# A change to a kernel

A Trainium2 kernel in raw Bass. Each change is traced through the code before it is run; then its result is given, and at the end why.

## The inputs

From the reference program:

~~~python
D_MODEL = 1024
BATCH = 1
SEQ = 512
DEPTH = 1
DEC_BATCH = 8
DEC_SEQ = 1
PAST_LEN = 2048
PAGE_SIZE = 128
EPS = 1e-6
POOL_WINDOWS = (2, 4, 8, 16)
N_POOL_GROUPS = len(POOL_WINDOWS)
D_POOL = D_MODEL
POOL_GROUP = D_POOL // N_POOL_GROUPS
POOL_HIST = max(POOL_WINDOWS) - 1
ATT_GROUPS = ((128, 1), (512, 4), (2048, 16))
N_ATT_GROUPS = len(ATT_GROUPS)
N_SLOTS = 8
HEAD_DIM = 64
N_HEADS = N_ATT_GROUPS * N_SLOTS
D_ATT = N_HEADS * HEAD_DIM
D_ATT_OUT = N_SLOTS * HEAD_DIM
D_FF = 2816
CONV_W = 3
D_IN = D_POOL + 3 * D_ATT + 2 * D_MODEL
IN_SPLITS = (D_POOL, D_POOL + D_ATT, D_POOL + 2 * D_ATT, D_POOL + 3 * D_ATT, D_POOL + 3 * D_ATT + D_MODEL)
kernel_name = 'hybrid_pool_dilated_attn_convffn_step'
_drawn_inputs = setup_inputs
def setup_inputs(seed: int = 0) -> dict:
    key = jax.random.key(seed)
    ks = jax.random.split(key, 28)
    f32 = jnp.float32
    def nrm(k, shape, s=1.0):
        return jax.random.normal(k, shape, f32) * s
    def gain(k):
        return 1.0 + nrm(k, (DEPTH, D_MODEL), 0.05)
    L = [min(win, PAST_LEN) for win, _ in ATT_GROUPS]
    return {
        'x_prompt': nrm(ks[0], (BATCH, SEQ, D_MODEL)),
        'x_sample': nrm(ks[1], (DEC_BATCH, DEC_SEQ, D_MODEL)),
        'c_prompt': nrm(ks[2], (BATCH, D_MODEL)),
        'c_sample': nrm(ks[3], (DEC_BATCH, D_MODEL)),
        'cache_k_w128': nrm(ks[4], (DEPTH, DEC_BATCH, L[0], N_SLOTS, HEAD_DIM)),
        'cache_v_w128': nrm(ks[5], (DEPTH, DEC_BATCH, L[0], N_SLOTS, HEAD_DIM)),
        'cache_k_w512': nrm(ks[6], (DEPTH, DEC_BATCH, L[1], N_SLOTS, HEAD_DIM)),
        'cache_v_w512': nrm(ks[7], (DEPTH, DEC_BATCH, L[1], N_SLOTS, HEAD_DIM)),
        'cache_k_w2048': nrm(ks[8], (DEPTH, DEC_BATCH, L[2], N_SLOTS, HEAD_DIM)),
        'cache_v_w2048': nrm(ks[9], (DEPTH, DEC_BATCH, L[2], N_SLOTS, HEAD_DIM)),
        'state_pool': nrm(ks[10], (DEPTH, DEC_BATCH, POOL_HIST, D_POOL)),
        'state_conv': nrm(ks[11], (DEPTH, DEC_BATCH, CONV_W - 1, 2 * D_FF)),
        'w_ada': nrm(ks[12], (DEPTH, D_MODEL, 6 * D_MODEL), 0.5 * D_MODEL ** -0.5),
        'b_ada': nrm(ks[13], (DEPTH, 6 * D_MODEL), 0.01),
        'g_pre_mix': gain(ks[14]),
        'g_post_mix': gain(ks[15]),
        'g_pre_ffn': gain(ks[16]),
        'g_post_ffn': gain(ks[17]),
        'w_in': nrm(ks[18], (DEPTH, D_MODEL, D_IN), D_MODEL ** -0.5),
        'w_pool_map': nrm(ks[19], (DEPTH, N_POOL_GROUPS, POOL_GROUP, POOL_GROUP), POOL_GROUP ** -0.5),
        'pool_scale': 1.0 + nrm(ks[20], (DEPTH, D_POOL), 0.1),
        'w_proj_pool': nrm(ks[21], (DEPTH, D_POOL, D_MODEL), D_POOL ** -0.5),
        'w_proj_att': nrm(ks[22], (DEPTH, D_ATT_OUT, D_MODEL), D_ATT_OUT ** -0.5),
        'w_out': nrm(ks[23], (DEPTH, D_MODEL, D_MODEL), D_MODEL ** -0.5),
        'w_up': nrm(ks[24], (DEPTH, D_MODEL, 2 * D_FF), D_MODEL ** -0.5),
        'w_conv': nrm(ks[25], (DEPTH, CONV_W, 2 * D_FF), CONV_W ** -0.5),
        'b_conv': nrm(ks[26], (DEPTH, 2 * D_FF), 0.01),
        'w_down': nrm(ks[27], (DEPTH, D_FF, D_MODEL), D_FF ** -0.5),
    }
def setup_inputs(seed=0):
    import zlib
    import numpy as np
    out = dict(_drawn_inputs(seed))
    spreads = {}
    factors = {'b_ada': 3.604, 'g_post_mix': 4.027, 'g_post_ffn': 4.133, 'b_conv': 8.0}
    for name, (base, spread) in spreads.items():
        noise = np.random.default_rng([zlib.crc32(name.encode()), seed]).standard_normal(out[name].shape)
        drawn = base * np.exp(spread * noise) if base else spread * noise
        out[name] = jnp.asarray(drawn.astype(out[name].dtype))
    for name, factor in factors.items():
        out[name] = (out[name] * factor).astype(out[name].dtype)
    return out
~~~

## The kernel

This version passes the check below. Parts that the changes do not touch are left out, as marked.

~~~python
from contextlib import ExitStack
import concourse.bass as bass
from concourse import mybir
F32 = mybir.dt.float32
F32R = mybir.dt.float32r
BF16 = mybir.dt.bfloat16
ALU = mybir.AluOpType
ACT = mybir.ActivationFunctionType
AX_X = mybir.AxisListType.X
P = 128
D = 1024
KT = D // P
TP = 512
NB = 8
TC = TP + NB
HALF = TC // 2
NS, HD = 8, 64
DA = NS * HD
DILS = (1, 4, 16)
NG = len(DILS)
WINS = tuple(P * d for d in DILS)
PAIRS = NS // 2
NR = 4
POOL_HIST = 15
FF = 2816
FT = FF // P
EPS = 1e-6
NEG = -1e30
BIG = 3e38
NADA = 6 * KT
MC = NB + 1
PROMPT = NB
BLK = 8
RAW = 4
UW = BLK * P
TAIL = POOL_HIST + NB
PRW = 32 - NS + NB * 32
CONV_TAIL = 2 + NB
NU = 15
STEPS = 8
TURN = [
# ... lines 42 to 47 left out
NA = 1
ADA = [0, 4, 1, 5, 2, 6, 3, 7] + list(range(8, 24))
SADA = 8
OADA = SADA + PAIRS * NA
LATE = (24 - OADA) // 2
UNITS = (
# ... lines 54 to 57 left out
N = {u: n for n, u in enumerate(UNITS)}
MID = [("map", 0), ("map", 1)] + [("pp", q) for q in range(8)] + [("pa", q) for q in range(4)]
SUMS = (
# ... lines 61 to 64 left out
SUM = {s: i for i, s in enumerate(SUMS)}
PLACE = {0: 0, 1: 1, 2: 2}
# ... lines 67 to 73 left out
LAST = {n: max(m for m in PLACE if m < n and PLACE[m] == PLACE[n]) for n in PLACE if any(PLACE[m] == PLACE[n] for m in PLACE if m < n)}
LAST_ROWS = [(0, slice(0, D // 2)), (0, slice(D // 2, D)), (1, slice(0, D)), (2, slice(0, D)), (3, slice(0, D // 2)), (3, slice(D // 2, D))]
SPLITS = sorted(PLACE)
SPLIT = {n: i for i, n in enumerate(SPLITS)}
def tiles(x):
    return x.rearrange("(k p) n -> p k n", p=P)
def unit_cols(n):
    return 6 * P if UNITS[n][0] == "down" and UNITS[n][2] == 2 else UW
def program(nc, ins, outs):
# ... lines 83 to 85 left out
    scratch = nc.dram_tensor("sample_qkv", (3 * NG, NB, DA), F32, kind="Internal").ap()
    with ExitStack() as ctx:
        def sem(name):
            return ctx.enter_context(nc.semaphore(name))
        def psum(name, shape):
            return ctx.enter_context(nc.psum_tensor(name, shape, F32))
        top = [2048]
        def region(nbytes):
            at = top[0]
            top[0] = at + (nbytes + 31) // 32 * 32
            assert top[0] <= 229344, top[0]
            return at
        def put(name, shape, dt, at):
            return nc.alloc_sbuf_tensor_at(name, [P, *shape], dt, offset=at)
        def new(name, shape, dt=F32):
            n = 2 if dt == BF16 else 4
            for s in shape:
                n *= s
            return put(name, shape, dt, region(n))
        FULL = KT * TC * 4
# ... lines 106 to 133 left out
        AW = KT * 2 * P * 4
# ... lines 135 to 142 left out
        def ada_slot(s):
            return ada_raw[s if s < SADA else 2 if s == SADA else 8 + s % 2 if s < OADA else 10 + (s - OADA) % 8]
# ... lines 145 to 149 left out
        S = new("S", [2, 2, 256])
        PT = new("PT", [2, 512])
# ... lines 152 to 165 left out
        a_m, a_f, gg_m, gg_f = (new(n, [KT, MC]) for n in ("a_m", "a_f", "gg_m", "gg_f"))
        ident, ones = new("ident", [P]), new("ones", [1])
        smpT = new("smpT", [PAIRS, 9, NB])
        u_tail = new("u_tail", [KT, TAIL])
# ... lines 170 to 212 left out
        hu_rows = put("hu_rows", [CONV_TAIL, P], F32, r_cv)
        acc = [psum("acc0", [P, 2, 512]), psum("acc1", [P, 2, 512])]
        psS = psum("psS", [P, 1024])
        psT = psum("psT", [P, 1024])
        psA, psM, psE = psS[:, 256:512], psS[:, 896:896 + 2 * MC], psS[:, 928:992]
        psO = psT[:, 512:768]
        psA_first, psM_first = [psA, psS[:, 512:768]], [psS[:, 896 + 2 * MC * i:896 + 2 * MC * (i + 1)] for i in range(2)]
        psR = acc[0][:, 0, 400:400 + 4 + NB]
        psA_late = [psS[:, 512 * (c % 2):512 * (c % 2) + 512] if c < LATE - 1 else psT[:, 512:1024] for c in range(LATE)]
        psM_late = [psT[:, 4 * MC * (c % 2):4 * MC * (c % 2 + 1)] for c in range(LATE)]
        accv = [a[:, :, 0:HALF] for a in acc]
        psX, psN = psT[:, 512:1024], [psS[:, 512:1024], psT[:, 0:512]]
        rs_p, rs_s1 = psT[:, 0:TP], psT[:, TP:TP + NB]
        rs_s = nrm[:, 5, 4:].unsqueeze(1).to_broadcast([P, KT, NB])
        def halves(x):
            return x.rearrange("p (a b) -> p a b", a=2)
        def by_class(x):
            return x.rearrange("p (r a i) -> p a i r", r=NR, a=2)
        def in_time(x):
            return x.rearrange("p a (i r) -> p a i r", r=NR)
        def blk(x, i):
            return x[:, i * P:(i + 1) * P]
        def cls(x, r):
            return x[:, r * (TC // NR):r * (TC // NR) + P]
# ... lines 237 to 240 left out
        ada_done, ada_rowed, folded, ada_out = sem("ada_done"), sem("ada_rowed"), sem("folded"), sem("ada_out")
# ... lines 242 to 284 left out
        def done(eng, u):
            eng.wait_ge(unit_done, N[u] + 1)
        def evacuated(eng, s):
            eng.wait_ge(acc_free[SUM[s] % 2], SUM[s] // 2 + 1)
        @block.sync
        def _(sp):
            def unit(u, src):
                n = N[u]
                if n >= RAW and n - RAW in SPLIT:
                    sp.wait_ge(lo_ready, SPLIT[n - RAW] + 1)
                elif n >= RAW:
                    sp.wait_ge(unit_done, n - RAW + 1)
                sp.dma_start(raw[:, n % RAW, 0:unit_cols(n)].rearrange("p (k n) -> p k n", n=src.shape[-1]), src).then_inc(raw_full[n % RAW], 16)
            def block_of(w, at, cols=P):
                return tiles(w)[:, :, at:at + cols]
# ... lines 300 to 320 left out
            def shifted(g, kv):
                j, n = ((4, 1016), (16, 1022), (89, 736))[g]
                a = caches[g][kv][0].rearrange("b l s d -> b (l s d)")[:, DA:]
                o = outs["new"][g][kv][1][0].rearrange("b l s d -> b (l s d)")[:, 0:(WINS[g] - 1) * DA]
                return tuple(x.rearrange("b (e j n) -> b e j n", e=16, n=n) for x in (o, a)), j
            def copy(g, j):
                for kv in range(2):
                    (o, a), _ = shifted(g, kv)
                    sp.dma_start(o[:, :, j:j + 1, :], a[:, :, j:j + 1, :]).then_inc(copy_done, 16)
            def rows_of(p, g, kv):
                o = outs["new"][g][kv][0][0, 0].rearrange("t s d -> t (s d)")[:, (p + PAIRS) * P - DA:(p + PAIRS + 1) * P - DA]
                return o.rearrange("(i r) c -> i r c", r=NR) if g else o
            def store_v(p, g):
                sp.wait_ge(v_nat, p * NG + g + 1)
                sp.dma_start(rows_of(p, g, 1), vN[:, g, :, :] if g else vN[:, 0, 3, :]).then_inc(v_out[g], 16)
            def store_k(p, g):
                i = p * NG + g
                sp.wait_ge(k_nat, i + 1)
                sp.dma_start(rows_of(p, g, 0), kN[:, i % 2, :, :] if g else kN[:, i % 2, 0, :]).then_inc(k_out[i % 2], 16)
# ... lines 340 to 352 left out
            def pair_unit(n):
                _, p, k = UNITS[n]
                if k < 9:
                    g, part = divmod(k, 3)
                    at = p * P + (D + part * NG * DA + g * DA)
                elif k < 11:
                    at = p * 2 * P + (k - 9) * P
                else:
                    at = p * 2 * P + (D + 3 * NG * DA + (k - 11) // 2 * D + (k - 11) % 2 * P)
                unit(UNITS[n], block_of(w_in, at))
# ... lines 363 to 369 left out
            def cached(i, kv):
                g, h = divmod(i, 2)
                return caches[g][kv][0, 4 * h:4 * h + 4].rearrange("b (i e) s d -> i b e (s d)", e=DILS[g])[:, :, 0, :]
            def load_k(i):
                if i < 2:
                    sp.wait_ge(ada_done, OADA - 1 + i)
                if i == 2:
                    done(sp, ("map", 0, 0))
                if i >= 4:
                    sp.wait_ge(score_sum, i - 3)
                sp.dma_start(kS[i][:, :, :], cached(i, 0)).then_inc(kS_full[i % 4], 16)
            def load_v(i):
                if i < 2:
                    sp.wait_ge(prod_done, i + 3)
                else:
                    sp.wait_ge(score_sum, i + 1)
                sp.dma_start(vS[i][:, :, :], cached(i, 1)).then_inc(vS_full, 16)
# ... lines 387 to 421 left out
            def proj_pool(i):
                unit(("pp", i, 0), block_of(ins["w_proj_pool"][0], i * P))
            def proj_att(i):
                unit(("pa", i, 0), tiles(ins["w_proj_att"][0])[:, :, i * 2 * P:(i + 1) * 2 * P])
# ... lines 426 to 525 left out
        def _(pool):
            n = [0]
            def step(ins_):
                n[0] += 1
                ins_.then_inc(pool_step, 1)
                pool.wait_ge(pool_step, n[0])
            step(pool.memset(ident[:, :], 0.0))
            step(pool.memset(ones[:, :], 1.0))
            step(pool.memset(eps[:, :], EPS))
            pool.affine_select(out=ident[:, :], in_=ident[:, :], compare_op=ALU.not_equal, fill=1.0, base=0,
                               pattern=[[-1, P]], channel_multiplier=1).then_inc(pool_k, 1)
            step(pool.memset(mask[:, :, :], 0.0))
# ... lines 538 to 592 left out
        def _(act):
            def split(n):
                if n not in SPLIT:
                    return
                act.wait_ge(raw_full[n % RAW], 16 * (n // RAW + 1))
                if n in LAST:
                    act.wait_ge(unit_done, LAST[n] + 1)
                if n == 2:
                    act.wait_ge(ada_done, SADA - 1)
                act.activation(w_hi[PLACE[n]][:, 0:unit_cols(n)], raw[:, n % RAW, 0:unit_cols(n)], ACT.Copy).then_inc(hi_ready, 1)
            def free(s):
                return acc_free[SUM[s] % 2]
            def of(s):
                return accv[SUM[s] % 2]
            act.wait_ge(c_loaded, 32)
            act.activation(c_tanh[0:MC, :], c_rows[0:MC, :], ACT.Tanh, scale=0.5).then_inc(c_tanhed, 1)
            act.wait_ge(silu_turned, 1)
            act.activation(siluT[:, 0:KT * MC].rearrange("p (k c) -> p k c", k=KT), acc[1][:, 0, 0:KT * MC].rearrange("p (k c) -> p k c", k=KT),
                           ACT.Copy, scale=0.5).then_inc(silu_out, 1)
            for i in range(8):
# ... lines 613 to 615 left out
            act.wait_ge(xs_turned, 1)
            act.activation(xsT[:, :, :], acc[0][:, 1, 256:256 + KT * NB].rearrange("p (a b) -> p a b", a=KT), ACT.Copy).then_inc(xs_out, 1)
            act.wait_ge(vec_turned, 1)
            act.activation(vec[:, :], acc[1][:, 1, 0:3 * 88], ACT.Copy).then_inc(vec_out, 1)
            def root(n):
                c = slice(0, 5 if n == 1 else 4 + NB)
                act.wait_ge(mean_ready, n)
                act.activation(nrm[:, 1, c], nrm[:, 0, c], ACT.Sqrt).then_inc(std_ready, 1)
# ... lines 624 to 636 left out
            def turned_weights(p, j):
                t = p * STEPS + j
                act.wait_ge(turned, t + 1)
                if t >= 2:
                    act.wait_ge(valued, t // 2)
                src, dst = (x.rearrange("p (h c n) -> p h c n", h=2, c=2)[:, :, 1 if j == 0 else 0:2, :] for x in (psT[:, 0:512], PT[:, t % 2, :]))
                act.activation(dst, src, ACT.Copy).then_inc(copied, 1)
            def exps(p, i):
                for j in (2 * i, 2 * i + 1):
                    t, lo = p * STEPS + j, P if j == 0 else 0
                    for h in range(2):
                        act.wait_ge(maxed, 2 * t + h + 1)
                        act.activation(S[:, t % 2, h, lo:], S[:, t % 2, h, lo:], ACT.Exp, bias=stat[:, j // 4, 0, h, j % 4:j % 4 + 1], scale=-1.0,
                                       accum_out=stat[:, j // 4, 1, h, j % 4:j % 4 + 1]).then_inc(expd, 1)
            def weights(p):
                act.wait_ge(gap_ready, p + 1)
                act.activation(wgt[:, :, :, :], gap[:, :, :, :], ACT.Exp).then_inc(wgt_ready, 1)
            def joined(p):
                act.wait_ge(o_joined, p + 1)
                act.activation(o_hi[:, p, 0:TP], oU[:, 0, :], ACT.Copy).then_inc(o_hid, 1)
# ... lines 657 to 691 left out
            for pos, (what, m) in enumerate(MID):
                u = (what, m, 0)
                if pos == 1:
                    weights(PAIRS - 1)
                    act.wait_ge(rows_turned, 1)
                    act.activation(smp_rows[0:3 * NG * NB, :], psS[0:3 * NG * NB, 0:DA], ACT.Copy).then_inc(smp_ready, 1)
                    act.wait_ge(smp_ready, 1)
                    act.dma_start(scratch.rearrange("m b n -> (m b) n"), smp_rows[0:3 * NG * NB, :]).then_inc(smp_stored, 16)
# ... lines 700 to 715 left out
                def merged_hi(i):
                    act.wait_ge(merged, i + 1)
                    act.activation(act_hi[:, i, :], tha[:, i, :], ACT.Copy).then_inc(act_ready, 1)
# ... lines 719 to 734 left out
            def late_evac(c):
                act.wait_ge(ada_done, OADA + 2 * c + 2)
                act.wait_ge(folded, OADA + 2 * c)
                act.activation(ada_rows[:, :, :, :].rearrange("p s a b -> p (s a b)"), psA_late[c], ACT.Copy).then_inc(ada_rowed, 2)
            def taken(s, m, n, gg, b, scale):
                if m >= 2:
                    act.wait_ge(ssqd, 7 * (n // 8) + m - 1)
                act.activation(halves(sq[:, m % 2, :]), of(s), ACT.Square, scale=scale).then_inc(squared, 1)
                if m >= 2:
                    act.wait_ge(mix_turned, n - 1)
                act.activation(halves(b[:, m % 2, :]), of(s), ACT.Identity, scale=gg[:, m, PROMPT:MC]).then_inc(mix_out, 1)
            def last_rows(n, dst):
                act.wait_ge(mix_turned, n)
                act.activation(dst[:, :, 7 * P:], psX.rearrange("p (a b) -> p a b", a=4), ACT.Copy).then_inc(rows_out, 1)
# ... lines 749 to 821 left out
            for m in range(8):
# ... lines 823 to 830 left out
                if m == 5:
                    act.wait_ge(hu_turned, 1)
                    act.activation(hu_rows[0:2 * FT, 0:8, :].rearrange("p a b -> p (a b)"), psS[0:2 * FT, :], ACT.Copy).then_inc(hu_rowed, 1)
                    act.wait_ge(hu_turned, 2)
                    act.activation(hu_rows[0:2 * FT, 8:CONV_TAIL, :].rearrange("p a b -> p (a b)"), psT[0:2 * FT, 0:2 * P], ACT.Copy).then_inc(hu_rowed, 1)
            root(4)
            last_rows(16, ffn_rows)
            act.wait_ge(ys_turned, 1)
            act.activation(ys_rows[0:NB, :], psS[0:NB, :], ACT.Copy).then_inc(ys_ready, 1)
        @block.vector
        def _(dve):
            n = [0]
            def mark(ins_):
                n[0] += 1
                ins_.then_inc(dve_step, 1)
                return n[0]
            def mine():
                dve.wait_ge(dve_step, n[0])
            def split(n):
                if n not in SPLIT:
                    return
                dve.wait_ge(hi_ready, SPLIT[n] + 1)
                cols = unit_cols(n)
                if n in LAST:
                    dve.wait_ge(unit_done, LAST[n] + 1)
                dve.tensor_tensor(w_lo[PLACE[n]][:, 0:cols], raw[:, n % RAW, 0:cols], w_hi[PLACE[n]][:, 0:cols].bitcast(F32), ALU.subtract).then_inc(lo_ready, 1)
            def free(s):
                return acc_free[SUM[s] % 2]
            def of(s):
                return accv[SUM[s] % 2]
            def ada_evac(s):
                dve.wait_ge(ada_done, s + 1)
                if s >= 2:
                    dve.wait_ge(folded, s - 1)
                dve.tensor_copy(ada_rows[:, s % 2, :, :].rearrange("p a b -> p (a b)"), psA_first[s % 2] if s < SADA else psA).then_inc(ada_rowed, 1)
            def modulation(s):
                dve.wait_ge(folded, (s | 1) + 1 if s < SADA else s + 1)
                t0 = 2 * ADA[s]
                dve.tensor_tensor(mod[:, t0:t0 + 2, :], (psM_first[s % 2] if s < SADA else psM).rearrange("p (a b) -> p a b", b=MC), vec[:, t0:t0 + 2].unsqueeze(2).to_broadcast([P, 2, MC]),
                                  ALU.add).then_inc(ada_out, 1)
            def gains(dst, k0, nk, scale0, g0, plus):
                v = vec[:, g0 + k0:g0 + k0 + nk].unsqueeze(2).to_broadcast([P, nk, MC])
                return dve.scalar_tensor_tensor(dst[:, k0:k0 + nk, :], mod[:, scale0 + k0:scale0 + k0 + nk, :], plus, v, ALU.add, ALU.mult)
# ... lines 874 to 876 left out
            dve.wait_ge(pool_k, 1)
            dve.tensor_reduce(fold4[:, :], ident[:, :].rearrange("p (j c) -> p c j", j=4)[:, 0:MC, :], AX_X, ALU.add)
            bs, b2 = slice(0, NB * NS), slice(NB * NS, P)
            for r in (bs, b2):
                dve.tensor_reduce(own_head[r, :], ident[r, r].rearrange("p (b h) -> p h b", h=NS), AX_X, ALU.add)
                ins_ = dve.tensor_reduce(own_sample[r, :], ident[r, r].rearrange("p (b h) -> p b h", h=NS), AX_X, ALU.add)
            ins_.then_inc(masks_ready, 1)
            mark(dve.tensor_reduce(ind4[:, 0, :], ident[:, :].rearrange("p (a b) -> p b a", b=4), AX_X, ALU.add))
            mine()
            mark(dve.tensor_scalar(ind4[:, 1, :], ind4[:, 0, :], -NEG, NEG, ALU.mult, ALU.add))
            mine()
            mark(dve.tensor_copy(near[:, :].rearrange("p (i r) -> p i r", r=NR), ident[:, :].unsqueeze(2).to_broadcast([P, P, NR])))
            dve.wait_ge(pool_k, 2)
            m3 = mask[:, 3, :].rearrange("p (a b) -> p a b", b=4)
# ... lines 891 to 927 left out
            def lo_of(u, k, base):
                dve.wait_ge(act_ready, base + k + 1)
                mine()
                dve.tensor_tensor(act_lo[:, k, 0:TP], u, act_hi[:, k, 0:TP].bitcast(F32), ALU.subtract).then_inc(act_split, 1)
            def normed(k):
                dve.tensor_tensor(uT[:, k, 0:TP], xT[:, k, :], rs_p, ALU.mult).then_inc(xr_ready, 1)
            def modulated(k):
                dve.wait_ge(xr_ready, k + 1)
                mark(dve.tensor_scalar(xT[:, k, :], uT[:, k, 0:TP], a_m[:, k, PROMPT:MC], mod[:, k, PROMPT:MC], ALU.mult, ALU.add))
# ... lines 937 to 979 left out
            def scored_steps(p, i):
                dve.wait_ge(scored, p * STEPS // 2 + i + 1)
                if p or i:
                    dve.wait_ge(turned, p * STEPS + 2 * i)
                dve.memset(seed[:, 11:12], 0.0)
                for j in (2 * i, 2 * i + 1):
                    t, lo = p * STEPS + j, P if j == 0 else 0
                    m = mask[:, 2 * (j // 4):2 * (j // 4) + 2, :].rearrange("p a b -> p (a b)")
                    for h in range(2):
                        at = 512 * h + 256 * (j % 2)
                        dve.tensor_tensor_reduce(S[:, t % 2, h, lo:], psS[:, at + lo:at + 256], m[:, lo:], -1.0, BIG, ALU.add, ALU.min,
                                                 stat[:, j // 4, 0, h, j % 4:j % 4 + 1]).then_inc(maxed, 1)
            def take_values(p, i):
                dve.wait_ge(valued, p * STEPS // 2 + i + 1)
                dve.tensor_copy(oU[:, i // 2, 2 * P * (i % 2):2 * P * (i % 2) + 2 * P], psO).then_inc(o_taken, 1)
# ... lines 995 to 1015 left out
            def join(p):
                in_order = lambda x: x.rearrange("p (r i) -> p i r", r=NR)
                timed = lambda x: x.rearrange("p (i r) -> p i r", r=NR)
                dve.wait_ge(share_spread, p + 1)
                dve.wait_ge(o_taken, (p + 1) * STEPS // 2)
                mark(dve.tensor_tensor(oU[:, 0, :], oU[:, 0, :], psT[:, 0:TP], ALU.mult))
                mark(dve.tensor_tensor(in_order(oU[:, 1, :]), in_order(oU[:, 1, :]), timed(psT[:, TP:2 * TP]), ALU.mult))
                mine()
                dve.tensor_tensor(timed(oU[:, 0, :]), timed(oU[:, 0, :]), in_order(oU[:, 1, :]), ALU.add).then_inc(o_joined, 1)
                dve.wait_ge(o_hid, p + 1)
                dve.tensor_tensor(o_lo[:, p, 0:TP], oU[:, 0, :], o_hi[:, p, 0:TP].bitcast(F32), ALU.subtract).then_inc(o_lod, 1)
# ... lines 1027 to 1066 left out
            def sample_scores(i):
                g, h = divmod(i, 2)
                dve.wait_ge(prod_done, i + 1)
                if i == 0:
                    dve.wait_ge(o_lod, PAIRS)
                src = kS[i][:, :, :].rearrange("p b (s d) -> p b s d", d=HD)
                dve.tensor_reduce(sall[:, g, 4 * h:4 * h + 4, :], src, AX_X, ALU.add).then_inc(score_sum, 1)
# ... lines 1074 to 1098 left out
            def merge_lo(i):
                dve.wait_ge(act_ready, 8 + i + 1)
                dve.tensor_tensor(act_lo[:, i, :], tha[:, i, :], act_hi[:, i, :].bitcast(F32), ALU.subtract).then_inc(merged_split, 1)
# ... lines 1102 to 1163 left out
            def sample_conv():
                dve.wait_ge(conv_turned, 1)
                for j in range(2):
                    src = psS[:, 512 * j:512 * j + NB * 2 * FT].rearrange("p (b m) -> p b m", b=NB)
                    w = vec[:, 88 + 44 * j:132 + 44 * j].unsqueeze(1).to_broadcast([P, NB, 2 * FT])
                    dve.tensor_tensor(cst[:, j, :].rearrange("p (b m) -> p b m", b=NB), src, w, ALU.mult).then_inc(conv_used, 1)
                dve.wait_ge(conv_used, 2)
                dve.tensor_tensor(hsc[:, :, :].rearrange("p b m -> p (b m)"), cst[:, 0, :], cst[:, 1, :], ALU.add).then_inc(hsc_ready, 1)
            def add_square(n, base, m):
                if m == 7:
                    return
                dve.wait_ge(squared, n + 1)
                if m:
                    dve.wait_ge(ssqd, base + m)
                dve.tensor_tensor(ssq[:, :], ssq[:, :], sq[:, m % 2, :], ALU.add).then_inc(ssqd, 1)
            def take_samples(s, n, gg):
                m = n % 8
                dve.wait_ge(mix_out, n + 1)
                dve.tensor_tensor(mixS[:, m, :], of(s)[:, 1, HALF - NB:], gg[:, m, 0:NB], ALU.mult).then_inc(free(s), 1)
            def rows(n, dst):
                m = n % 8
                dve.wait_ge(mix_turned, n + 1)
                dve.tensor_copy(dst[:, :, m * P:(m + 1) * P], psX.rearrange("p (a b) -> p a b", a=4)).then_inc(rows_out, 1)
            def late_modulation(c):
                s = OADA + 2 * c
                dve.wait_ge(folded, s + 2)
                t0 = 2 * ADA[s]
                dve.tensor_tensor(mod[:, t0:t0 + 4, :], psM_late[c].rearrange("p (a b) -> p a b", b=MC),
                                  vec[:, t0:t0 + 4].unsqueeze(2).to_broadcast([P, 4, MC]), ALU.add).then_inc(ada_out, 2)
            def update_samples():
                mark(dve.tensor_tensor(small[:, :, :], mixS[:, :, :], rs_s, ALU.mult))
                mine()
                return dve.tensor_tensor(xsT[:, :, :], xsT[:, :, :], small[:, :, :], ALU.add)
# ... lines 1197 to 1228 left out
            def scaled(t, k0, nk):
                c = slice(k0 * P, (k0 + nk) * P)
                dve.tensor_scalar(mix_rows[:, t, c], x_rows[:, t, c], nrm[:, 5, t:t + 1], None, ALU.mult).then_inc(xn_dve, 1)
# ... lines 1232 to 1244 left out
            def normed_odd(k):
                dve.wait_ge(xn_turned, k + 1)
                if k >= 4:
                    dve.wait_ge(act_split, 8 + k - 3)
                dve.tensor_scalar(un[:, k % 4, :], psN[1], a_f[:, k, PROMPT:MC], mod[:, 24 + k, PROMPT:MC], ALU.mult, ALU.add).then_inc(u_ready, 1)
# ... lines 1250 to 1266 left out
            split(N["up", 1, 0])
            for i in range(FT):
                m = i % 2
                for half in range(2):
                    s, e = ("up", i, half), 2 * i + half
                    evacuated(dve, s)
                    c, h = cv[half][m], he[half][m]
                    t = i + half * FT
                    w0, w1 = (vec[:, 88 + 44 * j + t:89 + 44 * j + t] for j in range(2))
                    dve.tensor_tensor(c[:, TP:TC], c[:, TP:TC], hsc[:, :, t], ALU.add)
                    dve.scalar_tensor_tensor(c[:, 0:TP], h[:, 1:1 + TP], w1, c[:, 0:TP], ALU.mult, ALU.add).then_inc(tap1, 1)
                    dve.wait_ge(tap1, e + 1)
                    dve.scalar_tensor_tensor(c[:, 0:TP], h[:, 0:TP], w0, c[:, 0:TP], ALU.mult, ALU.add).then_inc(taps, 1)
                    if e:
                        split(N[s] + 2)
                    if e == 2:
                        late_modulation(LATE - 2)
                    if e == 5:
                        late_modulation(LATE - 1)
                        dve.wait_ge(ada_out, 24)
                        gains(gg_f, 0, KT, 40, 72, 0.0).then_inc(gained, 1)
                        mark(dve.memset(ssq[:, :], 0.0))
                        mine()
                dve.wait_ge(gelud, i + 1)
                dve.wait_ge(taps, 2 * i + 2)
                dve.tensor_tensor(gm[m][:, :], gm[m][:, :], cv[1][m][:, :], ALU.mult).then_inc(gated, 1)
                dve.wait_ge(g_hid, i + 1)
                dve.tensor_tensor(g_lo[:, i, :], gm[m][:, :], g_hi[:, i, :].bitcast(F32), ALU.subtract).then_inc(g_lod, 1)
            for m in range(8):
                for part in range(3):
                    split(N["down", m, part] + 2)
                    if m and part == 0:
                        rows(8 + m - 1, ffn_rows)
                add_square(8 + m, 7, m)
                take_samples(("down", m), 8 + m, gg_f)
            inverse_root(4)
            dve.wait_ge(rooted, 4)
            dve.wait_ge(rows_out, 16)
            for t, c in LAST_ROWS:
                dve.scalar_tensor_tensor(ffn_rows[:, t, c], ffn_rows[:, t, c], nrm[:, 5, t:t + 1], x_rows[:, t, c], ALU.mult, ALU.add).then_inc(y_ready, 1)
                if t == 1:
                    update_samples().then_inc(ys_upd, 1)
        @block.tensor
        def _(pe):
            def blocks(s, slot, pairs, hi, lo, first=True, last=True):
                b = SUM[s] % 2
                for i, (blk_, t) in enumerate(pairs):
                    wh, wl = blk(w_hi[slot], blk_), blk(w_lo[slot], blk_)
                    for j, (w, x) in enumerate(((wh, hi), (wh, lo), (wl, hi))):
                        for half in range(2):
                            ins_ = pe.matmul(acc[b][:, half, 0:HALF], w, x[:, t, half * HALF:(half + 1) * HALF],
                                             start=first and i == 0 and j == 0, stop=last and i == len(pairs) - 1 and j == 2)
                return ins_
            def one_half(s, slot, pairs, hi, lo, half):
                c = slice(half * HALF, (half + 1) * HALF)
                for i, (blk_, t) in enumerate(pairs):
                    wh, wl = blk(w_hi[slot], blk_), blk(w_lo[slot], blk_)
                    for j, (w, x) in enumerate(((wh, hi), (wh, lo), (wl, hi))):
                        ins_ = pe.matmul(acc[SUM[s] % 2][:, half, 0:HALF], w, x[:, t, c], start=i == 0 and j == 0, stop=i == len(pairs) - 1 and j == 2)
                return ins_
            def ready(u):
                pe.wait_ge(lo_ready, SPLIT[N[u]] + 1)
                return PLACE[N[u]]
            def take(s):
                if SUM[s] >= 2:
                    pe.wait_ge(acc_free[SUM[s] % 2], SUM[s] // 2)
            put_in = {"scores": 0, "adas": 0, "folds": 0, "stats": 0}
            def first_bank_read():
                if put_in["scores"]:
                    pe.wait_ge(maxed, put_in["scores"])
                if put_in["adas"]:
                    pe.wait_ge(ada_rowed, put_in["adas"])
            def second_bank_read():
                if put_in["scores"]:
                    pe.wait_ge(maxed, put_in["scores"])
                if put_in["folds"]:
                    pe.wait_ge(ada_out, put_in["folds"])
                if put_in["stats"]:
                    pe.wait_ge(gap_ready, put_in["stats"])
            def ada(s):
                pe.wait_ge(ada_in[s % 8], 16 * (s // 8 + 1))
                out = psA
                if s >= SADA:
                    first_bank_read()
                else:
                    out = psA_first[s % 2]
                    if s >= 2:
                        pe.wait_ge(ada_rowed, s - 1)
                    if s >= 2 and s % 2:
                        pe.wait_ge(ada_out, s - 1)
                for k in range(KT):
                    ins_ = pe.matmul(out[32 * (k % 4):32 * (k % 4) + 32, :], siluT[:, MC * k:MC * k + 32], ada_slot(s)[:, k, :], start=k < 4, stop=k >= 4)
                ins_.then_inc(ada_done, 1)
                put_in["adas"] = s + 1
            def fold(s):
                pe.wait_ge(ada_rowed, (s | 1) + 1 if s < SADA else s + 1)
                if s % 2 == 0 or s >= SADA:
                    second_bank_read()
                out = psM_first[s % 2] if s < SADA else psM
                for i in range(2):
                    ins_ = pe.matmul(out[:, i * MC:(i + 1) * MC], ada_rows[:, s % 2, i, :], fold4[:, :], start=True, stop=True)
                ins_.then_inc(folded, 1)
                put_in["folds"] = s + 1
            pe.wait_ge(pool_k, 1)
            pe.wait_ge(c_ready, 1)
            for k in range(KT):
                ins_ = pe.transpose(acc[1][:, 0, k * MC:(k + 1) * MC], c_silu[0:MC, k * P:(k + 1) * P], ident[0:MC, 0:MC])
            ins_.then_inc(silu_turned, 1)
            def sums(x, first, last):
                for j in range(4):
                    pe.matmul(psR[:, j:j + 1], blk(x, j), ones[:, :], start=first and j == 0, stop=False)
                return pe.matmul(psR[:, 4:], ones[:, :].to_broadcast([P, P]), x[:, TP:TC], start=False, stop=last)
            def turn(n, b):
                pe.wait_ge(mix_out, n + 1)
                if n:
                    pe.wait_ge(rows_out, n)
                for t in range(4):
                    ins_ = pe.transpose(blk(psX, t), blk(b[:, n % 2, :], t), ident[:, :])
                ins_.then_inc(mix_turned, 1)
            def hi_pass(units, slots_, t, first, base, hidden):
                pe.wait_ge(act_ready, base + t + 1)
                pe.wait_ge(us_hid, hidden)
                for s, slot in zip(units, slots_):
                    for i, w in enumerate((w_hi, w_lo)):
                        for half in range(2):
                            pe.matmul(acc[SUM[s] % 2][:, half, 0:HALF], blk(w[slot], t), act_hi[:, t, half * HALF:(half + 1) * HALF],
                                      start=first and i == 0, stop=False)
            def lo_pass(units, slots_, t, last, base):
                pe.wait_ge(act_split, base + t + 1)
                for s, slot in zip(units, slots_):
                    for half in range(2):
                        ins_ = pe.matmul(acc[SUM[s] % 2][:, half, 0:HALF], blk(w_hi[slot], t), act_lo[:, t, half * HALF:(half + 1) * HALF],
                                         start=False, stop=last)
                    if last:
                        ins_.then_inc(unit_done, 1)
            def spread():
                pe.wait_ge(rooted, 1)
                for j in range(5):
                    ins_ = pe.transpose(psT[:, j * P:(j + 1) * P], nrm[:, 5, j:j + 1].to_broadcast([P, P]), ident[:, :])
                ins_.then_inc(rs_ready, 1)
            for i in range(8):
                t, k0 = i // 2, i % 2 * 4
                if i % 2 == 0:
                    pe.wait_ge(x_loaded[t], 16)
                if i >= 2:
                    pe.wait_ge(x_out, i - 1)
                for k in range(4):
                    at = 512 * (i % 2) + k * P
                    ins_ = pe.transpose(psT[:, at:at + P], x_rows[:, t, (k0 + k) * P:(k0 + k + 1) * P], ident[:, :])
                ins_.then_inc(x_turned, 1)
            pe.wait_ge(xs_loaded, 16)
            for k in range(KT):
                ins_ = pe.transpose(acc[0][:, 1, 256 + k * NB:256 + (k + 1) * NB], xs_rows[0:NB, k * P:(k + 1) * P], ident[0:NB, 0:NB])
            ins_.then_inc(xs_turned, 1)
            pe.wait_ge(vec_loaded, 16 * 9)
            for i in range(3):
                ins_ = pe.transpose(acc[1][:, 1, 88 * i:88 * i + 88], vec_rows[0:88, i, :], ident[0:88, 0:88])
            ins_.then_inc(vec_turned, 1)
            pe.wait_ge(silu_out, 1)
            pe.wait_ge(silu_zeroed, 1)
            ada(0)
            ada(1)
            pe.wait_ge(x_out, 8)
            spread()
            fold(0)
            fold(1)
            ada(2)
            ada(3)
            def first_units(t):
                if t == 0:
                    pe.wait_ge(xs_out, 1)
                    pe.wait_ge(vec_out, 1)
                two, slots_ = [("pair", 0, k) for k in range(2)], [ready(("pair", 0, k)) for k in range(2)]
                hi_pass(two, slots_, t, t == 0, 0, t // 2 + 1)
                lo_pass(two, slots_, t, t == KT - 1, 0)
            for j in range(1, 4):
                first_units(2 * j - 2)
                fold(2 * j)
                fold(2 * j + 1)
                first_units(2 * j - 1)
                if j < 3:
                    ada(2 * j + 2)
                    ada(2 * j + 3)
            first_units(6)
            first_units(7)
            pe.wait_ge(hist_loaded, 16)
            for k in range(KT):
                at = (k % 4) * NB * POOL_HIST + 512 * (k // 4)
                ins_ = pe.transpose(psT[:, at:at + NB * POOL_HIST], hist_rows[0:NB * POOL_HIST, k * P:(k + 1) * P],
                                    ident[0:NB * POOL_HIST, 0:NB * POOL_HIST])
            ins_.then_inc(hist_turned, 1)
            def scores(p, i):
                if i == 0:
                    evacuated(pe, ("pair", p, 0))
                    evacuated(pe, ("pair", p, 1))
                if i == 2:
                    evacuated(pe, ("pair", p, 6))
                    evacuated(pe, ("pair", p, 7))
                first_bank_read()
                second_bank_read()
                for j in (2 * i, 2 * i + 1):
                    for c in range(1 if j < 4 else 2):
                        for h in range(2):
                            rows = slice(64 * h, 64 * h + 64)
                            at = 512 * h + 256 * (j % 2)
                            if j == 0:
                                ins_ = pe.matmul(psS[:, at + P:at + 2 * P], blk(qkvT[rows, 0, :], 0), blk(qkvT[rows, 1, :], 0), start=True, stop=True)
                            elif j < 4:
                                ins_ = pe.matmul(psS[:, at:at + 2 * P], blk(qkvT[rows, 0, :], j), qkvT[rows, 1, (j - 1) * P:(j + 1) * P], start=True, stop=True)
                            else:
                                ins_ = pe.matmul(psS[:, at + c * P:at + (c + 1) * P], cls(qkvT[rows, 3 + 3 * c, :], j - 4), cls(qkvT[rows, 4 + 3 * c, :], j - 4),
                                                 start=True, stop=True)
                put_in["scores"] = 2 * (p * STEPS + 2 * i + 2)
                ins_.then_inc(scored, 1)
            def values(p, i):
                pe.wait_ge(copied, p * STEPS + 2 * i + 2)
                pe.wait_ge(v_nat, p * NG + (1, 2, 3, 3)[i])
                pe.wait_ge(k_nat, p * NG + (1, 1, 1, 3)[i])
                if p or i:
                    pe.wait_ge(o_taken, p * STEPS // 2 + i)
                for j in (2 * i, 2 * i + 1):
                    t = p * STEPS + j
                    for c in range(1 if j == 0 else 0, 2):
                        for h in range(2):
                            v = vN[:, 0, j - 1 + c, 64 * h:64 * h + 64] if j < 4 else vN[:, 1 + c, j - 4, 64 * h:64 * h + 64]
                            ins_ = pe.matmul(blk(psO, j % 2)[64 * h:64 * h + 64, :], v, PT[:, t % 2, (2 * h + c) * P:(2 * h + c + 1) * P],
                                             start=c == (1 if j == 0 else 0), stop=c == 1)
                ins_.then_inc(valued, 1)
            def turn_weights(p, j):
                t = p * STEPS + j
                pe.wait_ge(expd, 2 * t + 2)
                if t:
                    pe.wait_ge(copied, t)
                if j == 0 and p:
                    pe.wait_ge(o_lod, p)
                for h in range(2):
                    for c in range(1 if j == 0 else 0, 2):
                        ins_ = pe.transpose(blk(psT[:, 0:512], 2 * h + c), blk(S[:, t % 2, h, :], c), ident[:, :])
                ins_.then_inc(turned, 1)
            def turn_kv(p, k, which, done_):
                pe.wait_ge(hist_ready, 1)
                if p:
                    pe.wait_ge(o_lod, p)
                for r in range(4):
                    src = cls(qkvT[:, which, :], r) if k else blk(qkvT[:, which, :], r)
                    if k == 0 and which == 1:
                        if r:
                            continue
                        src = blk(qkvT[:, which, :], 3)
                    ins_ = pe.transpose(psT[:, 512 + r * P:512 + (r + 1) * P], src, ident[:, :])
                ins_.then_inc(done_, 1)
            def move_stat(p):
                pe.wait_ge(expd, 2 * STEPS * (p + 1))
                second_bank_read()
                put_in["stats"] = p + 1
                for b in range(4):
                    ins_ = pe.matmul(psE[:, 16 * b:16 * b + 16], blk(near[:, :], b), stat[:, 1, :, :, :].rearrange("p s h r -> p (s h r)"), start=True, stop=True)
                ins_.then_inc(stat_moved, 1)
            def spread_shares(p):
                pe.wait_ge(share_ready, p + 1)
                pe.wait_ge(copied, STEPS * (p + 1))
                pe.wait_ge(o_taken, STEPS // 2 * (p + 1))
                pe.wait_ge(v_nat, NG * (p + 1))
                pe.wait_ge(k_nat, NG * (p + 1))
                for g in range(2):
                    for b in range(4):
                        for h in range(2):
                            at = 512 * g + b * P
                            ins_ = pe.matmul(psT[64 * h:64 * h + 64, at:at + P], share[:, g, h, b:b + 1].to_broadcast([P, 64]), ident[:, :],
                                             start=True, stop=True)
                ins_.then_inc(share_spread, 1)
            for p in range(PAIRS):
                for what, k in TURN:
                    s = ("pair", p, k)
                    if what == "unit":
                        if p or k >= 2:
                            slot = ready(s)
                            take(s)
                            blocks(s, slot, [(i, i) for i in range(KT)], act_hi, act_lo).then_inc(unit_done, 1)
                    elif what == "v":
                        evacuated(pe, ("pair", p, 3 * k + 2))
                        if p or k:
                            pe.wait_ge(v_nat, p * NG + k)
                            pe.wait_ge(k_nat, p * NG + (1 if k else 0))
                            pe.wait_ge(o_taken, p * STEPS // 2 + k)
                        turn_kv(p, k, 3 * k + 2, v_turned)
                    elif what == "k":
                        evacuated(pe, ("pair", p, 3 * k + 1))
                        pe.wait_ge(v_nat, p * NG + (3 if k else 1))
                        if p or k:
                            pe.wait_ge(k_nat, p * NG + k)
                            pe.wait_ge(o_taken, p * STEPS // 2 + (3 if k else 0))
                        turn_kv(p, k, 3 * k + 1, k_turned)
                    elif what == "turn":
                        turn_weights(p, k)
                    elif what == "scores":
                        scores(p, k)
                    elif what == "values":
                        values(p, k)
                    elif what == "ada":
                        ada(SADA + p * NA + k)
                    elif what == "fold" and (p or k >= 0):
                        fold(SADA + p * NA + k)
# ... lines 1570 to 1573 left out
            def map_unit(m):
                n = N["map", m, 0]
                pe.wait_ge(raw_full[n % RAW], 16 * (n // RAW + 1))
                for q in range(4):
# ... lines 1578 to 1580 left out
                    for kt in range(2):
                        w = blk(raw[:, n % RAW, :], 4 * (q // 2) + 2 * kt + d)
                        for half in range(2):
                            ins_ = pe.matmul(acc[SUM["map", i] % 2][:, half, 0:HALF], w, uT[:, 2 * g + kt, half * HALF:(half + 1) * HALF],
                                             start=kt == 0, stop=kt == 1)
                    ins_.then_inc(unit_done if q == 3 else part_done, 1)
            def sample_in():
                pe.wait_ge(score_sum, 6)
                pe.wait_ge(tail_ready, 1)
                for g in range(NG):
                    ins_ = pe.transpose(psT[0:NB * NS, 512 + g * P:512 + (g + 1) * P], sall[:, g, :, :].rearrange("p a b -> p (a b)"), ident[:, :])
                ins_.then_inc(smp_in, 1)
            def sample_turn():
                pe.wait_ge(o_new_ready, 1)
                for g in range(NG):
                    ins_ = pe.transpose(psT[:, g * NB * NS:(g + 1) * NB * NS], sc[0:NB * NS, g * P:(g + 1) * P], ident[0:NB * NS, 0:NB * NS])
                ins_.then_inc(smp_turned, 1)
            def sample_values():
                pe.wait_ge(pr_ready, 1)
                pe.wait_ge(vS_full, 96)
                for g in range(NG):
                    for j in range(4):
                        for h in range(2):
                            rows = slice(64 * (j % 2) + 32 * h, 64 * (j % 2) + 32 * h + 32)
                            at = 32 - NS + 32 * (4 * h + j) - NS * j
                            ins_ = pe.matmul(psT[rows, 512:1024], prT[:, g, at:at + 32], vS[2 * g + h][:, j, :],
                                             start=g == 0 and j < 2, stop=g == NG - 1 and j >= 2)
                ins_.then_inc(pv_done, 1)
            def sample_out():
                pe.wait_ge(masks_ready, 1)
                pe.wait_ge(o_rowed, 1)
                for p in range(PAIRS):
                    ins_ = pe.matmul(psT[:, p * NB:(p + 1) * NB], o_rows[:, 2 * p:2 * p + 2, :].rearrange("p a b -> p (a b)"),
                                     own_sample[:, :], start=True, stop=True)
                ins_.then_inc(smp_summed, 1)
            for pos, (what, m) in enumerate(MID):
                if what == "map":
                    map_unit(m)
                    if m == 0:
# ... lines 1620 to 1622 left out
                        for p in range(PAIRS):
                            ins_ = pe.transpose(psS[0:9 * NB, p * P:(p + 1) * P], smpT[:, p, :, :].rearrange("p a b -> p (a b)"), ident[:, :])
                        ins_.then_inc(rows_turned, 1)
                    else:
# ... lines 1627 to 1629 left out
                if what == "pp":
# ... lines 1631 to 1639 left out
                    if m == 1:
                        pe.wait_ge(o_lod, PAIRS)
                        for k in range(KT):
                            ins_ = pe.transpose(psT[0:TAIL, k * P:(k + 1) * P], u_tail[:, k, :], ident[:, :])
                        ins_.then_inc(tail_turned, 1)
                    if m == 7:
# ... lines 1646 to 1685 left out
            def late_couple(c):
                late_ada(OADA + 2 * c)
                late_ada(OADA + 2 * c + 1)
            def late_fold(c):
                pe.wait_ge(ada_rowed, OADA + 2 * c + 2)
                if c:
                    pe.wait_ge(ada_out, OADA + 2 * c)
                for i in range(4):
                    ins_ = pe.matmul(psM_late[c][:, i * MC:(i + 1) * MC], ada_rows[:, i // 2, i % 2, :], fold4[:, :], start=True, stop=True)
                ins_.then_inc(folded, 2)
            for m in range(2, 8):
# ... lines 1697 to 1706 left out
                if m == 3:
                    pe.wait_ge(conv_loaded, 16)
                    for j in range(2):
                        for b in range(NB):
                            at = 512 * j + b * 2 * FT
                            ins_ = pe.transpose(psS[:, at:at + 2 * FT], conv_rows[0:2 * FT, 2 * b + j, :], ident[0:2 * FT, 0:2 * FT])
                    ins_.then_inc(conv_turned, 1)
                if m == 5:
# ... lines 1715 to 1733 left out
            def turn_normed(k):
# ... lines 1735 to 1743 left out
                for t in range(4):
                    ins_ = pe.transpose(blk(psN[k % 2], t), mix_rows[:, t, k * P:(k + 1) * P], ident[:, :])
                ins_.then_inc(xn_turned, 1)
            turn_normed(0)
# ... lines 1748 to 1776 left out
            for m in range(8):
# ... lines 1778 to 1788 left out
                if m == 5:
# ... lines 1790 to 1792 left out
                    for j in range(CONV_TAIL):
                        ins_ = pe.transpose((psS[0:2 * FT, j * P:(j + 1) * P] if j < 8 else psT[0:2 * FT, (j - 8) * P:(j - 7) * P]), hu_tail[:, :, j], ident[:, :])
                        if j in (7, CONV_TAIL - 1):
                            ins_.then_inc(hu_turned, 1)
# ... lines 1797 to 1804 left out
            for k in range(KT):
                ins_ = pe.transpose(psS[0:NB, k * P:(k + 1) * P], xsT[:, k, :], ident[:, :])
            ins_.then_inc(ys_turned, 1)
def kernel(**inputs):
# ... lines 1809 to 1813 left out
    for name, a in inputs.items():
        a = np.ascontiguousarray(a)
        arrays[f"in_{name}"] = a
        ins[name] = nc.dram_tensor(f"in_{name}", a.shape, mybir.dt.from_np(a.dtype), kind="ExternalInput").ap()
    names = []
    def out(name, *shape):
        names.append(f"out_{name}")
        return nc.dram_tensor(f"out_{name}", shape, F32, kind="ExternalOutput").ap()
# ... lines 1822 to 1830 left out
~~~

## The check

Each version is built for the chip and then run in the instruction-level simulator with its race detector on. The run must end, and the outputs must be finite and agree with the reference within bounds. A version can fail by a data race, a semaphore race, a deadlock, NaN or inf, wrong values, a read of memory that it has not written, or a refusal by the build. The simulator fills memory that was never written with NaN and refuses most reads of bytes that still belong to an earlier tile.

## Change 1, to the kernel above

~~~diff
--- before.py
+++ after.py
@@ -1399,6 +1399,9 @@
                                          start=False, stop=last)
                     if last:
                         ins_.then_inc(unit_done, 1)
+            def busy(n):
+                for _ in range(n):
+                    pe.transpose(psS[:, 0:P], ident[:, :], ident[:, :])
             def spread():
                 pe.wait_ge(rooted, 1)
                 for j in range(5):
@@ -1424,13 +1427,17 @@
             ins_.then_inc(vec_turned, 1)
             pe.wait_ge(silu_out, 1)
             pe.wait_ge(silu_zeroed, 1)
+            busy(13)
             ada(0)
+            busy(14)
             ada(1)
             pe.wait_ge(x_out, 8)
             spread()
             fold(0)
             fold(1)
+            busy(30)
             ada(2)
+            busy(18)
             ada(3)
             def first_units(t):
                 if t == 0:
~~~

### Trace

1. The diff, in order. Hunk 1 adds `busy(n)`: n PE transposes of `ident` into `psS[:, 0:P]`, no wait, no increment. Hunk 2 calls `busy(13)` before `ada(0)`, `busy(14)` between `ada(0)` and `ada(1)`, `busy(30)` after `fold(1)`, and `busy(18)` between `ada(2)` and `ada(3)`. No semaphore, allocation or other index changes.

2. Banks. `psS` is [128, 1024] fp32, 4096 bytes per partition, so two 2 KiB banks: columns 0–511 (call it X) and 512–1023 (Y). The busy target, columns 0–127, is in X. `psA = psS[:, 256:512]` is in X. `psA_first[1] = psS[:, 512:768]` and `psM_first` at 896–931 are in Y. `spread` writes `psT`, elsewhere.

3. Is the operand legal and written? `ident` is [128, 128] fp32 in SBUF; output is 128 fp32 columns in one bank; a transpose with an identity is the form used elsewhere, as in `spread`. The Pool engine's `affine_select` writes the diagonal and increments `pool_k`; PE ran `pe.wait_ge(pool_k, 1)` before its first transpose. That wait covers every `busy` read, and later readers in the printed lines only read `ident`.

4. Do the transposes spoil an accumulation group? The Trainium skill's PSUM page says `first_mm` clears bits over the whole bank in the written quadrants. `ada` opens four quadrant groups at k = 0..3 (`start=k < 4`) and closes them at k = 4..7 (`stop=k >= 4`). All `busy` calls lie between whole `ada` calls, and PSUM writes land in issue order, so no open group in X is hit. Data at columns 256–511 stays. This closes.

5. `busy(13)`: has anyone an access to X by then? The printed earlier PE work uses `psT` and `acc`. The first printed reader of X is `ada_evac(0)`, which needs `ada_done` at 1, and `ada(0)` comes after the 13 transposes on the same in-order engine. No conflict.

6. `busy(14)`: what follows `ada(0)`? Its last matmul does `.then_inc(ada_done, 1)`, value 1. On the vector engine `ada_evac(0)` runs `dve.wait_ge(ada_done, s + 1)`, that is 1; s < 2 skips the `folded` wait; then `dve.tensor_copy(..., psA_first[s % 2] ...)` reads columns 256–511 of X on all partitions. PE goes on at once with 14 transposes into columns 0–127 of X on all partitions. Before them PE has no wait on `ada_rowed`. Bytes are disjoint, bank and quadrants are the same.

7. Does anything else order that pair? In the old order `ada(1)` wrote `psS[:, 512:768]` in Y, so the read of X overlapped nothing. `fold(0)` waits `ada_rowed` at `(0 | 1) + 1 = 2`, but stands after `busy(14)` and `spread`. The read waits only for `ada(0)`, not for the transposes behind it. Neither direction is ordered. The skill's PSUM page says two engines in one bank × quadrant collide even at different addresses, and that hardware does not arbitrate. Where DVE stands in omitted lines could shift the timing, but supplies no edge on the PE side.

8. `busy(30)`: `fold(0)` and `fold(1)` each wait `ada_rowed` ≥ 2, so both first copies are complete. The folds write Y. DVE `modulation(0)` reads Y. `ada_evac(2)` needs `ada_done` 3, not yet given. This call is clean.

9. `busy(18)`: `ada(2)` writes X and raises `ada_done` to 3. `ada_evac(2)` needs 3 and `folded` ≥ 1; `folded` came from `fold(0)` earlier in PE order. Its copy reads X while 18 transposes write X. `ada(3)` waits `ada_rowed` ≥ 2 and `ada_out` ≥ 2, but after the transposes, and neither names the third copy. The same hazard again, with the transposes issued straight behind the releasing matmul.

10. Could a stall arise? `busy` neither waits nor increments, and PE queue order of the waits is unchanged, so counts match and no cycle is added. The scribbled columns 0–127 feed nothing: `scores` step j = 0 writes and reads from `P` in its 256-column slot, later steps overwrite.

11. Weighing. Data, operands and counts hold. Two unordered PE-write/DVE-read pairs share X: step 6 first, step 9 second. The first is met right after `ada(0)`, at the point where the original deliberately alternated banks. The forecast is a PSUM bank conflict reported as a data race, with a small remainder for schedules or a detector that keeps the two apart.

Verdict before the run: it fails with a data race (chance of passing: 12 in 100).

### Result

The version failed with a data race.

~~~text
PsumBankConflict: PSUM bank conflict (core 0): DVE READ(psS) and the earlier PE WRITE(psS) both use PSUM bank 4, partitions 0-31, and nothing orders them: the earlier instruction is PE instruction #86 and engine DVE is only synchronized with PE instructions through #72.
Prior Instruction I-4421 :  PE Matmult out=[dt.float32@psS_set:[[1024, 128], [1, 128]]] in=[dt.float32@ident_121_set:[[128, 128], [1, 128]], dt.float32@ident_121_set:[[128, 128], [1, 128]]] start_tensor_calc=True stop_tensor_calc=True is_transpose=True tile_size=(128, 128) tile_position=(0, 0) 
Current Instruction I-2705 : DVE TensorCopy wait:S[ada_done]>=1 out=[dt.float32@ada_rows_73_set:[[512, 128], [1, 256]]] in=[dt.float32@psS_set+256:[[1024, 128], [1, 256]]]  update:S[ada_rowed]++1
~~~

## Trying a fix

Step 6 found this: DVE's wait `ada_done` >= 1 covers PE through #72, and #86 is fourteen later, the last of `busy(14)`. Bank 4 must be avoided; step 9's pair needs the same. `acc[1][:, 0]` is free after PE's `silu_out` wait.

~~~diff
--- before.py
+++ after.py
@@ -1402,5 +1402,5 @@
             def busy(n):
                 for _ in range(n):
-                    pe.transpose(psS[:, 0:P], ident[:, :], ident[:, :])
+                    pe.transpose(acc[1][:, 0, 0:P], ident[:, :], ident[:, :])
             def spread():
                 pe.wait_ge(rooted, 1)
~~~

All four `busy` calls leave the banks that `ada_evac` and `modulation` read. ACT's silu copy is finished by PE's `silu_out` wait, the vector transposes lie in the other bank of `acc[1]`, and `first_units` starts its groups with `start` set, clearing the stale bits. No count changes. The remaining risk is an early reader of that bank in a left-out line, which seems unlikely. Chance of passing: 93 in 100.

The patched version passed the check.

The pass confirms the move of all four `busy` calls to `acc[1][:, 0, 0:P]`; it was not run on a chip. It cures the fault with no added wait or order, and keeps every filler transpose. "Bank 4 must be avoided" is too strong: a PE wait on `ada_rowed` at 1 before `busy(14)` and at 3 before `busy(18)` would also order both pairs, though whether the second wait could stall rests on left-out vector lines. `busy(18)` was not tested alone.

## Why change 1 failed

The rule is bank × quadrant exclusion, from the Trainium skill's PSUM page. Before the change PE followed `ada(0)` with `ada(1)`, which writes the other bank of `psS`; that alternation protected the copy. A chip would be exposed too: by that page, overlapping accesses raise `PSUM_COLLISION` and colliding reads mostly return wrong data, disjoint columns included.

The trace in hindsight. Steps 6 and 7 decided it, naming exactly the pair reported. Recounted, the two banks of step 2, the `ada_rowed` threshold 2 in `fold(0)` and step 9's thresholds hold.

The result settles the doubt in step 7 for the reported pair: the omitted DVE lines supply no edge. It also settles that disjoint columns of one bank do not satisfy the checker. The second pair, `busy(18)` against `ada_evac(2)`, was not reported by the failing run; the patched version lacks it, because all four `busy` calls now write a bank of `acc[1]`.

To carry over. When filler PE work is inserted behind a matmul that releases a copy out of PSUM, compare the filler's bank and quadrants, not its columns, with that copy's source; where they coincide, look for a PE wait on the copy's completion before the filler, or for a wait before the copy that covers the filler.
